# A change to a kernel

A Trainium2 kernel in raw Bass. Each change is traced through the code before it is run; then its result is given, and at the end why.

## The inputs

From the reference program:

~~~python
D_MODEL = 1024
BATCH = 1
SEQ = 256
DEPTH = 2
DEC_BATCH = 8
DEC_SEQ = 1
PAST_LEN = 2048
PAGE_SIZE = 128
D_A = D_MODEL // 2
D_B = D_MODEL // 2
CONV_A = 3
CONV_B = 31
D_IN = 3 * D_A + 2 * D_B
POOL_WINDOWS = (2, 4, 8, 16)
N_POOL = len(POOL_WINDOWS)
POOL_GROUP = D_MODEL // N_POOL
POOL_CTX = max(POOL_WINDOWS) - 1
D_FF = 2816
N_EXPERTS = 8
TOP_K = 2
D_FF_EXPERT = 3584
MOE_BLOCK = 128
N_EVEN = (DEPTH + 1) // 2
N_ODD = DEPTH // 2
EPS = 1e-6
kernel_name = "hybrid_conv_pool_moe_adaln_step"
_drawn_inputs = setup_inputs
def setup_inputs(seed: int = 0) -> dict:
    key = jax.random.key(seed)
    ks = jax.random.split(key, 32)
    f32 = jnp.float32
    nrm = lambda k, s, sc: jax.random.normal(k, s, f32) * sc
    D = D_MODEL
    return {
        "x_prompt": nrm(ks[0], (BATCH, SEQ, D), 1.0),
        "x_sample": nrm(ks[1], (DEC_BATCH, DEC_SEQ, D), 1.0),
        "state_a": nrm(ks[2], (N_EVEN, DEC_BATCH, CONV_A - 1, D_A), 1.0),
        "state_b": nrm(ks[3], (N_EVEN, DEC_BATCH, CONV_B - 1, D_B), 0.5),
        "state_c": nrm(ks[4], (N_ODD, DEC_BATCH, POOL_CTX, D), 1.0),
        "c_prompt": nrm(ks[5], (BATCH, D), 1.0),
        "c_sample": nrm(ks[6], (DEC_BATCH, D), 1.0),
        "w_ada": nrm(ks[7], (DEPTH, D, 6 * D), 0.5 * D ** -0.5),
        "b_ada": nrm(ks[8], (DEPTH, 6 * D), 0.02),
        "norm_mix": 1.0 + nrm(ks[9], (DEPTH, D), 0.02),
        "norm_ffn": 1.0 + nrm(ks[10], (DEPTH, D), 0.02),
        "norm_out": 1.0 + nrm(ks[11], (D,), 0.02),
        "w_in": nrm(ks[12], (N_EVEN, D, D_IN), D ** -0.5),
        "w_conv_a": nrm(ks[13], (N_EVEN, CONV_A, D_A), CONV_A ** -0.5),
        "w_conv_b": nrm(ks[14], (N_EVEN, CONV_B, D_B), CONV_B ** -0.5),
        "b_conv_b": nrm(ks[15], (N_EVEN, D_B), 0.02),
        "ln_b_g": 1.0 + nrm(ks[16], (N_EVEN, D_B), 0.02),
        "ln_b_b": nrm(ks[17], (N_EVEN, D_B), 0.02),
        "w_out": nrm(ks[18], (N_EVEN, D_A + D_B, D), (D_A + D_B) ** -0.5),
        "w_ffn_gate": nrm(ks[19], (N_EVEN, D, D_FF), D ** -0.5),
        "w_ffn_up": nrm(ks[20], (N_EVEN, D, D_FF), D ** -0.5),
        "w_ffn_down": nrm(ks[21], (N_EVEN, D_FF, D), D_FF ** -0.5),
        "w_pool": nrm(ks[22], (N_ODD, N_POOL, POOL_GROUP, POOL_GROUP), POOL_GROUP ** -0.5),
        "pool_scale": 1.0 + nrm(ks[23], (N_ODD, D), 0.1),
        "w_router": nrm(ks[24], (N_ODD, D, N_EXPERTS), D ** -0.5),
        "b_router": nrm(ks[25], (N_ODD, N_EXPERTS), 0.01),
        "w_exp_gate": nrm(ks[26], (N_ODD, N_EXPERTS, D, D_FF_EXPERT), D ** -0.5),
        "w_exp_up": nrm(ks[27], (N_ODD, N_EXPERTS, D, D_FF_EXPERT), D ** -0.5),
        "w_exp_down": nrm(ks[28], (N_ODD, N_EXPERTS, D_FF_EXPERT, D), D_FF_EXPERT ** -0.5),
    }
def setup_inputs(seed=0):
    import zlib
    import numpy as np
    out = dict(_drawn_inputs(seed))
    spreads = {}
    factors = {'norm_out': 22.027,
     'b_conv_b': 8.0,
     'ln_b_g': 24.739,
     'ln_b_b': 27.187,
     'norm_ffn': 5.357,
     'pool_scale': 9.843,
     'b_router': 8.0}
    for name, (base, spread) in spreads.items():
        noise = np.random.default_rng([zlib.crc32(name.encode()), seed]).standard_normal(out[name].shape)
        drawn = base * np.exp(spread * noise) if base else spread * noise
        out[name] = __import__('jax').numpy.asarray(drawn.astype(out[name].dtype))
    for name, factor in factors.items():
        out[name] = (out[name] * factor).astype(out[name].dtype)
    return out
~~~

## The kernel

This version passes the check below. Parts that the changes do not touch are left out, as marked.

~~~python
from contextlib import ExitStack
import concourse.bass as bass
from concourse import mybir
F32 = mybir.dt.float32
I32 = mybir.dt.int32
ALU = mybir.AluOpType
ACT = mybir.ActivationFunctionType
ENG = mybir.EngineType
AX_X = mybir.AxisListType.X
P = 128
D = 1024
DT = D // P
NP = 256
NS = 8
NT = NP + NS
# ... lines 16 to 19 left out
WINDOWS = (2, 4, 8, 16)
# ... lines 21 to 23 left out
NE = 8
# ... lines 25 to 27 left out
UNIT = 2048
RING = 14
BLK = 512
KH = 2
GRP = 32
WIDE = 160
SMALL = 64
BOTH = WIDE + SMALL
CAPS = (WIDE, SMALL)
FITS = (96, 32)
ROLES = ("large", "small")
MOST = {"large": WIDE // GRP, "small": SMALL // GRP}
VARIANTS = (("narrow", (3, 2)), ("tiny", (3, 1)), ("slim", (5, 1)), ("mid", (5, 2)))
TINY, SLIM = 0, 2
RANK_AT = (0, 6, 1, 7, 2, 4, 3, 5)
PAIRS = NE // 2
QUAD = 4
SPAN = DFE // QUAD
SPLIT = ((0, 512), (QUAD * 512, 384))
GMAX = BOTH // GRP
DQ = D // QUAD
# ... lines 49 to 56 stand in the diff
TILES = ((0, P), (P, P), (NP, NS))
IN_ORDER = (4, 3, 1, 2, 0)
FFN_STEPS = -(-DFF // BLK)
SUPER = 4 * BLK
SUPERS = 6 * D // SUPER
def ada_steps(layer, sb):
    return [("ada", layer, sb, k) for k in range(DT)] + [("turn", layer, sb)]
def schedule():
    steps = [("cond",), ("ada", 0, 0, 0), ("x", 0), ("x", 1), ("x", 2), ("x", 3), ("ada", 0, 0, 1), ("x", 4), ("x", 5),
             ("x", 6), ("x", 7), ("ada", 0, 0, 2), ("params",), ("ada", 0, 0, 3), ("ada", 0, 0, 4), ("norm0",),
             ("ada", 0, 0, 5), ("states",), ("ada", 0, 0, 6), ("ada", 0, 0, 7), ("turn", 0, 0)]
    for i, blk in enumerate(IN_ORDER):
        steps.append(("in", blk))
        if i in (1, 3):
            late = ada_steps(0, 1 + i // 2)
            steps += late[:DT]
        elif i in (2, 4):
# ... lines 74 to 76 left out
    steps += late[:2] + [("ssq", 1)] + late[2:6] + [("gate", 0), ("up", 0), ("new_ab",), ("gate", 1), ("up", 1)] + late[6:8]
    late = late[8:] + ada_steps(1, 1)
    for i in range(2, FFN_STEPS):
        steps += [("gate", i)] + late[:1] + [("up", i)] + late[1:3]
# ... lines 81 to 83 left out
    steps += [("state_c",), ("down", 0), ("down", 1)] + late[:2] + [("ssq", 2)] + late[2:]
    return steps
def pair_loads():
    starts, at = [], 0
    for role, kind, half in PHASES:
        for i in DOWN_LOADS[half] if kind == "down" else range(DT):
            size = DOWN_PARTS[i] * D if kind == "down" else QUAD * SPLIT[half][1]
            starts.append((role, kind if kind == "down" else f"{kind}{half}", i, at, size))
            at += size
    assert at % (RING * UNIT) == 0 and len(starts) == PAIR_LOADS
    return starts, at
LOADS, PAIR_SPAN = pair_loads()
def loads_before(end):
    at = end - RING * UNIT
    if at > 0:
        return sum(start < at for _, _, _, start, _ in LOADS)
    return -sum(start - PAIR_SPAN >= at for _, _, _, start, _ in LOADS)
def ffn_tiles(i):
    return range(4 * i, min(4 * i + 4, FT))
def weight_stream(w_ada, w_in, w_out, w_gate, w_up, w_down, w_pool):
    units = []
    def block(w, c0, cols=BLK):
        rows = w.shape[0] // P
        for k0 in range(0, rows, 4):
            kn = min(4, rows - k0)
            units.append((w[k0 * P:(k0 + kn) * P, c0:c0 + cols].rearrange("(k p) n -> p k n", p=P), kn, cols))
    for step in schedule():
        if step[0] == "ada":
            _, layer, sb, k = step
            units.append((w_ada[layer][k * P:(k + 1) * P, sb * SUPER:(sb + 1) * SUPER]
                          .rearrange("p (k n) -> p k n", k=4), 4, BLK))
        elif step[0] in ("in", "down"):
            block({"in": w_in, "down": w_down}[step[0]][0], step[1] * BLK)
        elif step[0] == "out":
            block(w_out[0][step[2] * DA:(step[2] + 1) * DA, :], step[1] * BLK)
        elif step[0] in ("gate", "up"):
            c0 = step[1] * BLK
# ... lines 121 to 128 stand in the diff
OUT0_BANKS = (3, 4, 5, 0, 6, 7, 2, 1)
def step_of(g, groups, most):
    return 1 + most - groups if g == groups - 1 else 1
def columns_of(role, g):
    return WIDE - (g + 1) * GRP if role == "large" else WIDE + g * GRP
def bank_uses():
    u = []
    turn = [0]
    def tiles(labels):
        for label in labels:
            u.append((label, turn[0] % 6))
            turn[0] += 1
    for step in schedule():
        if step[0] == "cond":
            u.append(("cond", 0))
        elif step[0] == "params":
# ... lines 145 to 163 left out
        elif step[0] == "down":
            tiles(f"down{4 * step[1] + t}" for t in range(4))
        elif step == ("ssq", 2):
            tiles(["ssq2"])
        elif step[0] in ("gate", "up"):
            tiles(f"{step[0]}{t}" for t in ffn_tiles(step[1]))
        elif step[0] in ("ln_sum", "ln_ssq"):
# ... lines 171 to 184 left out
def build(nc, x_prompt, x_sample, state_a, state_b, state_c, c_prompt, c_sample, w_ada, b_ada, norm_mix,
# ... lines 186 to 190 left out
    UNITS0 = len(units)
    SLOT0 = -UNITS0 % RING
    plan, bank_total = bank_uses()
    with ExitStack() as ctx:
        def sb(name, shape, dt=F32):
            return ctx.enter_context(nc.sbuf_tensor(name, shape, dt))
        def sem(name):
            return ctx.enter_context(nc.semaphore(name))
        bank = [ctx.enter_context(nc.psum_tensor(f"bank{b}", [P, 512], F32)) for b in range(8)]
        filled = [sem(f"bank{b}_filled") for b in range(8)]
        emptied = [sem(f"bank{b}_emptied") for b in range(8)]
        ring = sb("ring", [P, RING, UNIT])
        ring_loaded = [sem(f"ring{s}_loaded") for s in range(RING)]
        expert_loaded = [sem(f"expert{s}_loaded") for s in range(LOAD_SEMS)]
        ring_used = sem("ring_used")
        ROWS = sb("ROWS", [P, 3072])
        HT = sb("HT", [P, DT * NT])
        BIG = sb("BIG", [P, FT * NT])
        MIX = sb("MIX", [P, 4224])
        xT = sb("xT", [P, DT, NT])
        def cut(region, at, *dims):
# ... lines 212 to 214 left out
            v = region[:, at:at + n]
# ... lines 216 to 247 left out
        h_rows = cut(ROWS, 0, 3, D)
        xg = cut(HT, 0, DT, BOTH)
        sil = cut(MIX, 0, MOST["large"], 512)
        out_rows = cut(MIX, 0, GMAX, DQ)
        slot_row = cut(MIX, 2560, BOTH)
        hid_t = sb("hid_t", [P, 3328])
        new_c_rows = cut(hid_t, 0, 2, D)
        COND = sb("COND", [P, 2444])
# ... lines 256 to 260 left out
        before = cut(COND, 1220, P)
# ... lines 262 to 265 left out
        hidT = {("large", 0): [cut(hid_t, g * 512, 512) for g in range(MOST["large"])],
                ("large", 1): [cut(hid_t, 2560 + g * 384, 384) if g < 2 else cut(MIX, 2784 + (g - 2) * 384, 384)
                               for g in range(MOST["large"])],
                ("small", 0): [cut(COND, g * 512, 512) for g in range(MOST["small"])],
                ("small", 1): [cut(COND, 1024 + g * 384, 384) for g in range(MOST["small"])]}
        pick = [cut(MIX, 3936, BOTH), cut(HT, DT * BOTH, BOTH), cut(COND, 1792, BOTH)]
# ... lines 272 to 274 left out
        place = [cut(BIG, (2 * NE + g) * NT, NT) for g in range(GMAX - 1)] + [cut(COND, 1792 + BOTH, NT)]
# ... lines 276 to 279 left out
        y_rows = h_rows
# ... lines 281 to 284 left out
        count = sb("count", [P, 16])
# ... lines 286 to 288 left out
        slot_i = sb("slot_i", [P, 4 * MOST["large"]], I32)
        slot_col = sb("slot_col", [P, 2, 2, MOST["large"]])
# ... lines 291 to 323 left out
        flag = sb("flag", [P, 2 * NE + 1], I32)
        pm_rows = nc.dram_tensor("pm_rows", [2 * NE, NT], F32).ap()
        s = {}
        def on(name):
            if name not in s:
                s[name] = sem(name)
            return s[name]
# ... lines 331 to 347 left out
        def head(i):
            w, here = WINDOWS[i], slice(2 * i, 2 * i + 2)
            first = bufs[i % 2][:, here, 16:16 + w - 1]
            return nc.vector.scalar_tensor_tensor(first, first, float(w), share[:, 0:w - 1].unsqueeze(1).to_broadcast([P, 2, w - 1]),
                                          ALU.mult, ALU.mult)
        def difference(i):
            w, here = WINDOWS[i], slice(2 * i, 2 * i + 2)
            return nc.vector.scalar_tensor_tensor(diff[:, here, 0:NP], bufs[i % 2][:, here, 16:], 1.0 / w, hT[:, here, 0:NP],
                                          ALU.mult, ALU.subtract)
        def each_pair(eng, kind, tag, ps, body):
# ... lines 358 to 363 left out
            with nc.body(loop, valid_engines=[kind]):
                turn_back = eng.mark_branch_hint_location()
                j = nc.snap(step, min_val=0, max_val=PAIRS - 1)
                form = eng.value_load(flag[0:1, bass.ds(ps * PAIRS + j, 1)], min_val=0, max_val=3)
# ... lines 368 to 370 left out
            for name, groups in VARIANTS:
# ... lines 372 to 374 left out
                with nc.body(f"{tag}_{name}", valid_engines=[kind]):
                    if name != "narrow":
                        turn_back = eng.mark_branch_hint_location()
                    body(ps * PAIRS + j, j, groups)
# ... lines 379 to 387 left out
        def _(sp):
            sp.dma_start(c_rows[0:1, :], c_prompt).then_inc(on("c_loaded"), 16)
            sp.dma_start(c_rows[1:NC, :], c_sample).then_inc(on("c_loaded"), 16)
            def weights(n):
                src, kn, cols = units[n]
                if n >= RING:
                    sp.wait_ge(ring_used, n - RING + 1)
                dst = ring[:, (n + SLOT0) % RING, 0:kn * cols].rearrange("p (k n) -> p k n", k=kn)
                sp.dma_start(dst, src).then_inc(ring_loaded[n % RING], 16)
            weights(0)
            sp.dma_start(x_rows[:, 0:2, :], x_prompt[0].rearrange("(t p) d -> p t d", p=P)).then_inc(on("x_loaded"), 16)
            sp.dma_start(x_rows[0:NS, 2, :], x_sample[:, 0, :]).then_inc(on("x_loaded"), 16)
            weights(1)
            sp.dma_start(bada_rows[0:96, :], b_ada.rearrange("l (t p) -> (l t) p", p=P)).then_inc(on("vec_loaded"), 16)
            sp.dma_start(conv_b_rows[0:KB * CT, :], w_conv_b[0].rearrange("k (t p) -> (k t) p", p=P)).then_inc(on("vec_loaded"), 16)
            sp.dma_start(conv_a_rows[0:KA * CT, :], w_conv_a[0].rearrange("k (t p) -> (k t) p", p=P)).then_inc(on("vec_loaded"), 16)
            at = 0
            for v in (norm_mix.rearrange("l (t p) -> (l t) p", p=P), norm_ffn.rearrange("l (t p) -> (l t) p", p=P),
# ... lines 406 to 409 left out
                sp.dma_start(vec_rows[at:at + n, :], v).then_inc(on("vec_loaded"), 16)
                at += n
            weights(2)
            weights(3)
            weights(4)
            sp.dma_start(state_b_rows[0:120, :, :], state_b[0].rearrange("b k d -> (b k) d").rearrange("(s p) d -> p s d", p=120)).then_inc(on("states_loaded"), 16)
            sp.dma_start(state_a_rows[0:2 * NS, :], state_a[0].rearrange("b k d -> (b k) d")).then_inc(on("states_loaded"), 16)
            for n in range(5, UNITS0):
                weights(n)
            gate_v = w_exp_gate[0].rearrange("e (k p) f -> e k p f", p=P)
            up_v = w_exp_up[0].rearrange("e (k p) f -> e k p f", p=P)
            split1 = SPLIT[1][0]
            down_0 = w_exp_down[0][:, 0:split1, :].rearrange("e (j p i) d -> e j p (i d)", j=QUAD, p=P)
            down_1 = w_exp_down[0][:, split1:DFE, :].rearrange("e (j p i) d -> e j p (i d)", j=QUAD, p=P)
            ring_flat = ring[:].rearrange("p s n -> p (s n)")
# ... lines 425 to 431 stand in the diff
                    if kind == "down":
                        src = down_0[e, i // 2, :, (i % 2) * size:(i % 2 + 1) * size] if i < 8 else down_1[e, i - 8]
                    else:
                        c0, _ = SPLIT[int(kind[-1])]
                        src = (gate_v if kind[0] == "g" else up_v)[e, i, :, c0:c0 + size]
# ... lines 437 to 443 stand in the diff
                return sp.value_load(flag[0:1, bass.ds(i + NE, 1)], min_val=0, max_val=NE - 1)
            pair_units([0], 0, first=True)
            with sp.Fori(1, PAIRS) as i:
                pair_units([expert_at(i * 2), expert_at(i * 2 + 1)], i * PAIR_LOADS)
            passes = sp.value_load(flag[0:1, 2 * NE:2 * NE + 1], min_val=1, max_val=2)
            with sp.If(passes == 2):
                with sp.Fori(0, PAIRS) as i:
                    pair_units([expert_at(i * 2), expert_at(i * 2 + 1)], (i + PAIRS) * PAIR_LOADS)
                sp.wait_ge(on("small_out_done"), 2 * PAIRS)
            sp.wait_ge(on("small_out_done"), PAIRS)
            sp.dma_start(out_gain, norm_out.unsqueeze(0).to_broadcast([P, D])).then_inc(on("out_gain_loaded"), 16)
            for t in range(3):
                n = TILES[t][1]
                sp.wait_ge(on("y_made"), 2 * t + 2)
                dst = y_sample[:, 0, :] if t == 2 else y_prompt[0, t * P:(t + 1) * P, :]
                sp.dma_start(dst, y_rows[0:n, t, :]).then_inc(on("y_stored"), 16)
            sp.wait_ge(on("y_stored"), 3 * 16)
        @block.gpsimd
        def _(pool):
# ... lines 463 to 497 left out
            for j in range(QUAD):
                here, half = slot_i[j * GRP:(j + 1) * GRP, :], 2 * MOST["large"]
                link(g.iota(here[:, 0:half], [[CAPS[0], 2], [GRP, MOST["large"]]], base=GRP, channel_multiplier=-1))
                link(g.iota(here[:, half:2 * half], [[CAPS[1], 2], [GRP, MOST["large"]]], base=1, channel_multiplier=1))
            link(g.iota(count_i[:], [[1, 16]], base=1, channel_multiplier=0))
            g.tensor_copy(slot_col[:].rearrange("p r a b -> p (r a b)"), slot_i[:])
            link(g.tensor_copy(count[:], count_i[:]))
# ... lines 505 to 541 left out
            g.memset(h_rows[:, 2, :], 0.0).then_inc(on("rows_cleared"), 1)
            pool.wait_ge(filled[plan["pool7"][0]], plan["pool7"][1])
            g.iota(slot_row[:, 0:WIDE].bitcast(I32), [[-1, WIDE]], base=WIDE, channel_multiplier=0).then_inc(on("slots_i"), 1)
            g.iota(slot_row[:, WIDE:BOTH].bitcast(I32), [[1, SMALL]], base=1, channel_multiplier=0).then_inc(on("slots_i"), 1)
# ... lines 546 to 548 left out
        def _(act):
# ... lines 550 to 555 left out
            def wait_bank(label):
                b, n = plan[label]
                act.wait_ge(filled[b], n)
                return bank[b]
# ... lines 560 to 568 left out
            for d in range(1, DT, 2):
                empty(f"x{d}", a.activation(xT[:, d, :], wait_bank(f"x{d}")[:, 0:NT], ACT.Copy))
# ... lines 571 to 594 left out
            for j in range(2):
                src = wait_bank(f"state_b{j}")[:, 0:480].rearrange("p (t b k) -> p t b k", t=2, b=NS)
                for t in range(2):
                    ins = a.activation(st_b[:, 2 * j + t, :, 0:KB - 1], src[:, t], ACT.Copy)
# ... lines 599 to 602 left out
            for t in range(CT):
                src = wait_bank("state_a")[:, 0:64].rearrange("p (t b k) -> p t b k", t=CT, b=NS)
                ins = a.activation(st_a[:, t, :, 0:KA - 1], src[:, t], ACT.Copy)
# ... lines 606 to 608 left out
            def ada_copy(layer, sb):
# ... lines 610 to 613 left out
                empty(label, a.activation(ada_part, wait_bank(label)[:], ACT.Copy))
# ... lines 615 to 620 left out
            for step in steps[steps.index(("in", IN_ORDER[0])):]:
# ... lines 622 to 633 left out
                elif step[1] == 1:
                    for t in range(CT):
                        label = f"in1_{t}"
                        empty(label, a.activation(a_c[:, t, :], wait_bank(label)[:, 0:NT], ACT.Copy))
# ... lines 638 to 654 left out
            def store_new_ab():
                for i, (label, rows, dst) in enumerate((
# ... lines 657 to 659 left out
                    empty(label, a.activation(new_rows[0:rows, i, :], wait_bank(label)[0:rows, :], ACT.Copy))
# ... lines 661 to 663 left out
            for i in range(FFN_STEPS):
                for t in ffn_tiles(i):
                    empty(f"gate{t}", a.activation(hid0[:, t, :], wait_bank(f"gate{t}")[:, 0:NT], ACT.Silu))
# ... lines 667 to 672 left out
            for j in range(2):
                src = wait_bank(f"state_c{j}")[:, 0:480].rearrange("p (t b k) -> p (t b) k", t=4, b=NS)
                dst = st_c[:, 4 * j:4 * j + 4].rearrange("p t b k -> p (t b) k")
                empty(f"state_c{j}", a.activation(dst, src, ACT.Copy))
# ... lines 677 to 679 left out
            shifts(2)
            ada_copy(1, 2)
            squares(3)
            root_mean(3)
            shifts(3)
            for j in range(2):
                label = f"new_c_prompt{j}"
                empty(label, a.activation(new_c_rows[0:CTX, 0, j * 512:(j + 1) * 512], wait_bank(label)[0:CTX, :], ACT.Copy))
            def rows(t):
                n = TILES[t][1]
                for h in range(2):
                    label = f"rows{t}{h}"
                    empty(label, a.activation(h_rows[0:n, t, h * 512:(h + 1) * 512], wait_bank(label)[0:n, :], ACT.Copy))
            rows(0)
            rows(1)
            act.wait_ge(on("centred_logits"), 1)
# ... lines 696 to 709 stand in the diff
                        cols = SPLIT[half][1]
                        for g in range(n):
# ... lines 712 to 717 stand in the diff
                    ins = a.activation(out_rows[:, i:i + n, :], bank[OUT_BANKS["large"][i // 2]][:, 0:n * DQ]
                                       .rearrange("p (t n) -> p t n", t=n), ACT.Copy)
                ins.then_inc(on("large_rows_ready"), 1)
                act.wait_ge(on("small_out_done"), p + 1)
                n, at = groups[1], MOST["large"]
                a.activation(out_rows[:, at:at + n, :], bank[OUT_BANKS["small"][0]][:, 0:n * DQ]
                             .rearrange("p (t n) -> p t n", t=n), ACT.Copy).then_inc(on("small_rows_ready"), 1)
            for j in range(2):
                landed(f"new_c_prompt{j}")
                landed(f"new_c_sample{j}")
            act.dma_start(new_c_prompt[0, 0], new_c_rows[0:CTX, 0, :]).then_inc(on("new_stored"), 16)
# ... lines 729 to 734 stand in the diff
                act.dma_start(dst.rearrange("p e n -> p (e n)"),
                              spread.to_broadcast([P, NE * NT])).then_inc(on("tables_spread"), 16)
            act.wait_ge(on("flags_ready"), 1)
            passes = act.value_load(flag[0:1, 2 * NE:2 * NE + 1], min_val=1, max_val=2)
            with act.Fori(0, passes) as ps:
                each_pair(act, ENG.Activation, "act", ps, pair_scalar)
            a.preload_act_table_set("natural_log_exp_and_others")
            for t in range(3):
                n = TILES[t][1]
                for h in range(2):
                    act.wait_ge(on("y_turned"), 2 * t + h + 1)
                    ins = a.activation(sil[0:n, 2 * t + h - (t == 2), :], bank[TAIL_BANKS[2 * t + h]][0:n, :], ACT.Square,
                                       scale=ROOT_MEAN, accum_out=out_ssq[0:n, t, h:h + 1])
                    link(ins)
                    if h == 0:
                        link(a.activation(out_ssq[0:n, t, 0:1], out_ssq[0:n, t, 0:1], ACT.Identity, bias=eps[0:n, :]))
# ... lines 751 to 755 left out
        def _(dve):
# ... lines 757 to 762 left out
            def wait_bank(label):
                b, n = plan[label]
                dve.wait_ge(filled[b], n)
                return bank[b]
# ... lines 767 to 770 left out
            dve.sem_inc(on("x_updated"), DT)
# ... lines 772 to 782 left out
            def add_ada(layer, sb):
                n = SUPERS * layer + sb + 1
                label = f"turn{layer}_{sb}"
                here = slice(16 * sb, 16 * sb + 16)
                src = wait_bank(label)[:].rearrange("p (f j c) -> p j f c", f=4, j=4)[:, :, :, 0:NC]
                empty(label, v.tensor_tensor(mod[:, layer, here, :].rearrange("p (j f) c -> p j f c", j=4), src,
                                             bada[:, layer, here].rearrange("p (j f) -> p j f", j=4).unsqueeze(3)
# ... lines 790 to 812 left out
            v.reciprocal(share[:], count[:])
# ... lines 814 to 899 left out
            for i in range(FFN_STEPS):
                for t in ffn_tiles(i):
                    label = f"up{t}"
                    src = wait_bank(label)
                    gb, gn = plan[f"gate{t}"]
# ... lines 905 to 919 left out
            block_residual("down", 2, gate_of(1))
# ... lines 921 to 1004 left out
            v.tensor_copy(flag[:], flag_f[:]).then_inc(on("flags_ready"), 1)
# ... lines 1006 to 1013 left out
            def pick_matrix(p):
                for t in range(3):
                    for r, here in enumerate((slice(0, WIDE), slice(WIDE, BOTH))):
                        ins = v.tensor_scalar(pick[t][:, here], slot_row[:, here], pos_tab[:, t, bass.ds(p * 2 + r, 1)], None,
# ... lines 1018 to 1024 left out
            dve.wait_ge(on("flags_ready"), 1)
            passes = dve.value_load(flag[0:1, 2 * NE:2 * NE + 1], min_val=1, max_val=2)
            def blocks_of(prod, cols):
                return prod.rearrange("p (j b i) -> p j i b", j=QUAD, b=GRP)
            def pair_vector(p, j, groups):
                for r, (role, n) in enumerate(zip(ROLES, groups)):
                    i = j * 2 + r
                    for g in range(n):
                        v.scalar_tensor_tensor(place[r * MOST["large"] + g], posb[:, bass.ds(i, 1), :].rearrange("p o n -> p (o n)"),
                                               slot_col[:, r, bass.ds(pass_now[0], 1), g:g + 1].rearrange("p a b -> p (a b)"),
                                               wgtb[:, bass.ds(i, 1), :].rearrange("p o n -> p (o n)"),
                                               ALU.is_equal, ALU.mult).then_inc(on("place_ready"), step_of(g, n, MOST[role]))
                dve.wait_ge(on("gathered"), p * 4 + 4)
                pick_matrix(p + 1)
                for s in range(2):
                    for role, n in zip(ROLES, groups):
                        most, half = MOST[role], HALVES[role][s]
                        cols = SPLIT[half][1]
                        for g in range(n):
                            dve.wait_ge(on(f"{role}_silu"), p * 2 * most + (s * most + g + 1))
                            dve.wait_ge(on(f"{role}_up_done"), p * 2 * most + (s * most + g + 1))
                            here, prod = hidT[role, half][g], bank[GATE_BANKS[role][g]][:, 0:cols]
                            v.tensor_tensor(prod, prod, here, ALU.mult).then_inc(on(f"{role}_hid"), step_of(g, n, most))
                            dve.wait_ge(on(f"{role}_hid"), p * 2 * most + (s * most + g + 1))
                            v.transpose(here, blocks_of(prod, cols)).then_inc(on(f"{role}_hidT"), step_of(g, n, most))
                dve.wait_ge(on("large_out_done"), p + 1)
                n = min(2, groups[0] - 2)
                v.tensor_copy(out_rows[:, 2:2 + n, :], bank[OUT_BANKS["large"][1]][:, 0:n * DQ]
                              .rearrange("p (t n) -> p t n", t=n)).then_inc(on("large_rows_ready"), 1)
                for h in range(2):
                    for i in range(QUAD):
                        dve.wait_ge(on("scattered"), p * DT + (h * QUAD + i + 1))
                        residual(2 * i + h, bank[PLACE_BANKS[h][i]], gate_of(3)).then_inc(on("x_updated"), 1)
                dve.wait_ge(on("x_updated"), p * DT + 2 * DT)
# ... lines 1059 to 1063 left out
            with dve.Fori(0, passes) as ps:
# ... lines 1065 to 1067 left out
            for t in range(3):
                n = TILES[t][1]
                dve.wait_ge(on("y_root"), t + 1)
                for h in range(2):
                    here = slice(h * 512, (h + 1) * 512)
                    v.scalar_tensor_tensor(y_rows[0:n, t, here], bank[TAIL_BANKS[2 * t + h]][0:n, :], out_root[0:n, t, 1:2],
                                           out_gain[0:n, here], ALU.mult, ALU.mult).then_inc(on("y_made"), 1)
        @block.tensor
        def _(pe):
            t_ = nc.tensor
            next_unit = [0]
            def claim(label):
# ... lines 1080 to 1082 left out
                return bank[b]
            def fill(label, ins):
                ins.then_inc(filled[plan[label][0]], 1)
            def unit():
                n = next_unit[0]
                next_unit[0] += 1
                pe.wait_ge(ring_loaded[n % RING], 16 * (n // RING + 1))
                src, kn, cols = units[n]
                return ring[:, (n + SLOT0) % RING, 0:kn * cols].rearrange("p (k n) -> p k n", k=kn)
            def frees(ins):
                if next_unit[0] > 1:
                    ins.then_inc(ring_used, 1)
            def turn(out, in_, rows):
                return t_.transpose(out, in_, ident[0:rows, 0:rows])
# ... lines 1097 to 1131 left out
            def column_sums(label, src, ready=None):
                b = claim(label)
                for t in range(CT):
                    if ready:
                        pe.wait_ge(on(ready), t + 1)
                    ins = t_.matmul(b[:, 0:NT], ones[:], src[:, t, :], start=(t == 0), stop=(t == CT - 1))
                fill(label, ins)
            def squares_sum(n):
                b = claim(f"ssq{n}")
                if n == 3:
                    for d in range(DT):
                        pe.wait_ge(on("sq_ready"), n * DT + d + 1)
                        ins = t_.matmul(b[:, 0:NT], ones[:], sq[:, d, :], start=(d == 0), stop=(d == DT - 1))
                elif n:
                    pe.wait_ge(on("squares_added"), n)
                    ins = t_.matmul(b[:, 0:NT], ones[:], sq[:, 0, :], start=True, stop=True)
                else:
                    pe.wait_ge(on("sq_ready"), DT)
                    for d in range(DT):
                        ins = t_.matmul(b[:, 0:NT], ones[:], sq[:, d, :], start=(d == 0), stop=(d == DT - 1))
                fill(f"ssq{n}", ins)
            def ada(layer, sb, k):
                label = f"acc{layer}_{sb}"
                b = claim(label) if k == 0 else bank[plan[label][0]]
                w = unit()
                for j in range(4):
                    ins = t_.matmul(b[32 * j:32 * j + 32, :], csT[:, k, :], w[:, j, :],
                                    start=(k == 0), stop=(k == DT - 1), skip_group_check=True)
                    if j == 0:
                        frees(ins)
                if k == DT - 1:
                    fill(label, ins)
            def ada_turn(layer, sb):
# ... lines 1165 to 1167 left out
                for f in range(4):
                    ins = t_.transpose(b[:, f * P:(f + 1) * P], ada_part[:, f * P:(f + 1) * P], ident[:])
                fill(label, ins)
            banks_of = {}
            def gemm_unit(labels, src, k0, k_tiles, ready=None, k_outer=False):
# ... lines 1173 to 1177 left out
                for f, k in pairs:
# ... lines 1179 to 1183 left out
                    ins = t_.matmul(banks_of[label][:, 0:NT], w[:, k, f * P:(f + 1) * P], src(k0 + k),
                                    start=(k0 + k == 0), stop=(k0 + k == k_tiles - 1))
                    if f == 0 and k == 0:
                        frees(ins)
# ... lines 1188 to 1202 left out
            def hid0_ready(k):
                bk, n = plan[f"up{k}"]
# ... lines 1205 to 1211 left out
            def new_ab():
                pe.wait_ge(on("up_a_ready"), 1)
                pe.wait_ge(on("up_b_ready"), 1)
                for label, src in (("new_a_prompt", up_a[:, :, NP:]), ("new_a_sample", st_a[:, :, :, KA - 1]),
# ... lines 1216 to 1218 left out
                    for t in range(CT):
                        ins = t_.transpose(b[0:n, t * P:(t + 1) * P], src[:, t, :], ident[:])
                    fill(label, ins)
            for step in schedule():
# ... lines 1223 to 1252 left out
                elif kind in ("gate", "up"):
                    gemm([f"{kind}{t}" for t in ffn_tiles(step[1])], h_tile, DT,
                         h_ready(1) if (kind, step[1]) == ("gate", 0) else None)
# ... lines 1256 to 1263 left out
                elif kind == "down":
                    gemm([f"down{4 * step[1] + f}" for f in range(4)], hid_tile, FT, None if step[1] else hid0_ready)
            def new_c(what, c0, n):
                for j in range(2):
                    label = f"new_c_{what}{j}"
                    b = claim(label)
                    for t in range(4):
                        ins = t_.transpose(b[0:n, t * P:(t + 1) * P], hT[:, 4 * j + t, c0:c0 + n], ident[:])
                        if (what, j, t) == ("prompt", 0, 0):
                            ins.then_inc(ring_used, 1)
# ... lines 1274 to 1278 left out
            for d in range(DT):
# ... lines 1280 to 1283 left out
                for k in range(2):
                    ins = t_.matmul(b[:, 0:NT], w[:, 2 * g + k, (d % 2) * P:(d % 2 + 1) * P], diff[:, 2 * g + k, :],
                                    start=(k == 0), stop=(k == 1))
                    if d == 0 and k == 0:
                        frees(ins)
# ... lines 1289 to 1292 left out
            def keep_on(times):
                for _ in range(times):
                    t_.matmul(bank[0][:, 0:P], ident[:], ones[:], start=True, stop=True, skip_group_check=True)
# ... lines 1296 to 1301 left out
            for k in range(DT):
                pe.wait_ge(on("h_ready"), 3 * DT + k + 1)
                ins = t_.matmul(b[0:NE, 0:NT], router[:, k, :], hT[:, k, :], start=(k == 0), stop=(k == DT - 1))
            fill("logits_t", ins)
            def rows(t):
                c0, n = TILES[t]
                for h in range(2):
                    label = f"rows{t}{h}"
                    b = claim(label)
                    for k in range(4):
                        ins = t_.transpose(b[0:n, k * P:(k + 1) * P], hT[:, 4 * h + k, c0:c0 + n], ident[:])
# ... lines 1313 to 1323 left out
            b = claim("positions")
            t_.matmul(b[:, 0:3 * NE], before[:], mask[:].rearrange("p t e -> p (t e)"), start=True, stop=False,
                      skip_group_check=True)
            for r in range(3):
                n = 3 - r
                ins = t_.matmul(b[:, (r + 1) * NE:4 * NE].rearrange("p (a e) -> p a e", a=n), ones[:],
                                mask[:, r, :].unsqueeze(1).to_broadcast([P, n, NE]), start=False, stop=(r == 2),
                                skip_group_check=True)
            fill("positions", ins)
            pe.wait_ge(emptied[0], bank_total[0])
            keep_on(10)
            pe.wait_ge(on("pm_ready"), 1)
            b = claim("turned")
            for t, (c0, n) in enumerate(TILES):
                ins = turn(b[0:2 * NE, c0:c0 + n], pm_sorted[0:n, t, :], n)
            fill("turned", ins)
# ... lines 1340 to 1360 stand in the diff
                def load(parts):
                    n = next_load[0]
                    next_load[0] += 1
                    _, _, _, start, size = LOADS[n]
                    at = start % (RING * UNIT)
                    pe.wait_ge(expert_loaded[n % LOAD_SEMS], p * 64 + 16 * (n // LOAD_SEMS + 1))
                    return n, ring_flat[:, at:at + size].rearrange("p (k n) -> p k n", k=parts)
                def bank_free(role, kind, s, g):
                    most = MOST[role]
                    if kind == "up":
# ... lines 1371 to 1382 stand in the diff
                        n, w = load(QUAD)
                        if (role, kind, s) == ("large", "gate", 0) and k % 2 == 0:
                            pe.wait_ge(on("xg_ready"), p * 4 + (k // 2 + 1))
                        for g in range(groups):
                            if k == 0:
                                bank_free(role, kind, s, g)
                            c0 = columns_of(role, g)
                            for i in range(QUAD):
                                ins = t_.matmul(bank[GATE_BANKS[role][g]][i * GRP:(i + 1) * GRP, 0:cols],
                                                xg[:, k, c0:c0 + GRP], w[:, :, i * cols // QUAD:(i + 1) * cols // QUAD],
                                                start=(k == 0), stop=(k == DT - 1))
                                if n and g == 0 and i == 0:
# ... lines 1395 to 1406 stand in the diff
                        for jj in range(parts):
                            c0 = (2 * u + jj if half == 0 else 3 * (u - 8) + jj) * GRP
                            for g in range(groups):
                                b = bank[OUT_BANKS[role][g // 2]]
                                for i in range(QUAD):
                                    ins = t_.matmul(b[i * GRP:(i + 1) * GRP, (g % 2) * DQ:(g % 2 + 1) * DQ],
                                                    hidT[role, half][g][:, c0:c0 + GRP], w[:, jj, i * DQ:(i + 1) * DQ],
                                                    start=bool(first and jj == 0 and g % 2 == 0),
                                                    stop=bool(last and jj == parts - 1), skip_group_check=True)
                                    if jj == 0 and g == 0 and i == 0:
# ... lines 1417 to 1447 stand in the diff
                c0, n = TILES[t]
                for k in rows:
                    ins = t_.transpose(bank[TAIL_BANKS[2 * t + h]][0:n, k * P:(k + 1) * P], xT[:, 4 * h + k, c0:c0 + n],
                                       ident[:])
                return ins
            for first, rows in enumerate(((0, 2), (1, 3))):
                pe.wait_ge(on("x_updated"), passes * (PAIRS * DT) + (first + 1) * QUAD)
                for t in range(2):
                    for h in range(2):
                        ins = turn_back(t, h, rows)
                        if first:
                            ins.then_inc(on("y_turned"), 1)
            pe.wait_ge(on("samples_added"), passes * PAIRS)
            for h in range(2):
                turn_back(2, h, range(4)).then_inc(on("y_turned"), 1)
_INS = ['x_prompt', 'x_sample', 'state_a', 'state_b', 'state_c', 'c_prompt', 'c_sample', 'w_ada', 'b_ada', 'norm_mix',
# ... lines 1464 to 1468 left out
def kernel(**inputs):
# ... lines 1470 to 1483 left out
    return tuple(r.results[0][f"out_{i}_dram"] for i in range(len(_OUTS)))
~~~

## The check

Each version is built for the chip and then run in the instruction-level simulator with its race detector on. The run must end, and the outputs must be finite and agree with the reference within bounds. A version can fail by a data race, a semaphore race, a deadlock, NaN or inf, wrong values, a read of memory that it has not written, or a refusal by the build. The simulator fills memory that was never written with NaN and refuses most reads of bytes that still belong to an earlier tile.

## Change 1, to the kernel above

~~~diff
--- before.py
+++ after.py
@@ -49,8 +49,8 @@
 DOWN_PARTS = (2, 2, 2, 2, 2, 2, 2, 2, 3, 3, 3, 3)
 DOWN_UNITS = len(DOWN_PARTS)
 HALVES = {"large": (0, 1), "small": (1, 0)}
-PHASES = tuple((role, kind, HALVES[role][f])
-               for kind, f in (("gate", 0), ("up", 0), ("gate", 1), ("up", 1), ("down", 0), ("down", 1)) for role in ROLES)
+PHASES = tuple((role, kind, HALVES[role][f]) for f in range(2) for role in ROLES for kind in ("gate", "up")) + tuple(
+    (role, "down", HALVES[role][f]) for f in range(2) for role in ROLES)
 DOWN_LOADS = (range(0, 8), range(8, DOWN_UNITS))
 PAIR_LOADS = 2 * (4 * DT + DOWN_UNITS)
 LOAD_SEMS = PAIR_LOADS // 4
@@ -121,8 +121,8 @@
             block((w_gate if step[0] == "gate" else w_up)[0], c0, min(BLK, DFF - c0))
     units.append((w_pool[0].rearrange("g (k p) n -> p (g k) n", p=P), 8, 256))
     return units
-GATE_BANKS = {"large": (0, 1, 2, 3, 4), "small": (5, 6)}
-OUT_BANKS = {"large": (0, 1, 2), "small": (7,)}
+GATE_BANKS = {"large": (0, 1, 4, 5, 6), "small": (2, 3)}
+OUT_BANKS = {"large": (4, 5, 6), "small": (7,)}
 GATHER_BANKS = (0, 1, 2, 3)
 PLACE_BANKS = ((0, 1, 2, 3), (4, 5, 6, 7))
 TAIL_BANKS = (0, 1, 2, 3, 4, 5)
@@ -425,7 +425,7 @@
             def pair_units(experts, base, first=False):
                 for n, (role, kind, i, start, size) in enumerate(LOADS):
                     at = start % (RING * UNIT)
-                    if first and n == DT:
+                    if first and n == 2 * DT:
                         sp.wait_ge(on("flags_ready"), 1)
                         experts.append(expert_at(1))
                     e = experts[ROLES.index(role)]
@@ -437,7 +437,9 @@
                     end = start + size
                     if n + 1 < PAIR_LOADS and LOADS[n + 1][:3] == ("small", "gate0", 0):
                         end += LOADS[n + 1][4]
-                    if (role, kind, i) != ("small", "gate0", 0):
+                    if first and n < RING:
+                        sp.wait_ge(ring_used, UNITS0 - (RING - 1 - n))
+                    elif (role, kind, i) != ("small", "gate0", 0):
                         sp.wait_ge(ring_used, base + (UNITS0 + loads_before(end)))
                     sp.dma_start(ring_flat[:, at:at + size], src).then_inc(expert_loaded[n % LOAD_SEMS], 16)
             def expert_at(i):
@@ -696,14 +698,12 @@
             a.activation(pr[:], lg[:], ACT.Exp).then_inc(on("exp_ready"), 1)
             act.wait_ge(on("rows_cleared"), 1)
             rows(2)
-            def take_batch(p, groups):
-                here = slice(columns_of("large", groups[0] - 1), columns_of("small", groups[1]))
+            def take_batch(p):
                 for b in GATHER_BANKS:
                     act.wait_ge(on("gathered"), p * 4 + (b + 1))
-                    src = bank[b][:, 0:2 * BOTH].rearrange("p (t n) -> p t n", t=2)[:, :, here]
-                    a.activation(xg[:, 2 * b:2 * b + 2, here], src, ACT.Copy).then_inc(on("xg_ready"), 1)
+                    src = bank[b][:, 0:2 * BOTH].rearrange("p (t n) -> p t n", t=2)
+                    a.activation(xg[:, 2 * b:2 * b + 2, :], src, ACT.Copy).then_inc(on("xg_ready"), 1)
             def pair_scalar(p, j, groups):
-                take_batch(p, groups)
                 for s in range(2):
                     for role, n in zip(ROLES, groups):
                         most, half = MOST[role], HALVES[role][s]
@@ -712,6 +712,7 @@
                             act.wait_ge(on(f"{role}_gate_done"), p * 2 * most + (s * most + g + 1))
                             a.activation(hidT[role, half][g], bank[GATE_BANKS[role][g]][:, 0:cols],
                                          ACT.Silu).then_inc(on(f"{role}_silu"), step_of(g, n, most))
+                take_batch(p + 1)
                 act.wait_ge(on("large_out_done"), p + 1)
                 for i in range(0, groups[0], 4):
                     n = min(2, groups[0] - i)
@@ -729,6 +730,7 @@
             act.dma_start(new_c_sample[0, :, CTX - 1, :], new_c_rows[0:NS, 1, :]).then_inc(on("new_stored"), 16)
             act.wait_ge(on("pmT_ready"), 1)
             act.dma_start(pm_rows, pmT[:]).then_inc(on("pm_rows_stored"), 16)
+            take_batch(0)
             act.wait_ge(on("pm_rows_stored"), 16)
             for i, dst in enumerate((posb, wgtb)):
                 spread = pm_rows[i * NE:(i + 1) * NE, :].rearrange("e n -> (e n)").unsqueeze(0)
@@ -1340,21 +1342,20 @@
             keep_on(8)
             for bk in range(7):
                 pe.wait_ge(emptied[bk], bank_total[bk])
-            pe.wait_ge(on("flags_ready"), 1)
-            passes = pe.value_load(flag[0:1, 2 * NE:2 * NE + 1], min_val=1, max_val=2)
             ring_flat = ring[:].rearrange("p s n -> p (s n)")
             L, S = MOST["large"], MOST["small"]
-            def gather(p, groups):
-                lo, hi = columns_of("large", groups[0] - 1), columns_of("small", groups[1])
+            def gather(p):
                 pe.wait_ge(on("pick_ready"), p + 1)
                 for b in GATHER_BANKS:
-                    pe.wait_ge(on("x_updated"), p * DT + (b + 1))
                     for i in range(2):
                         d = 2 * b + i
                         for t in range(3):
-                            ins = t_.matmul(bank[b][:, i * BOTH + lo:i * BOTH + hi], h_rows[:, t, d * P:(d + 1) * P],
-                                            pick[t][:, lo:hi], start=(i == 0 and t == 0), stop=(t == 2), skip_group_check=True)
+                            ins = t_.matmul(bank[b][:, i * BOTH:(i + 1) * BOTH], h_rows[:, t, d * P:(d + 1) * P], pick[t][:],
+                                            start=(i == 0 and t == 0), stop=(t == 2), skip_group_check=True)
                     ins.then_inc(on("gathered"), 1)
+            gather(0)
+            pe.wait_ge(on("flags_ready"), 1)
+            passes = pe.value_load(flag[0:1, 2 * NE:2 * NE + 1], min_val=1, max_val=2)
             def pair_tensor(p, j, groups):
                 next_load = [0]
                 count = dict(zip(ROLES, groups))
@@ -1371,12 +1372,10 @@
                         pe.wait_ge(on(f"{role}_silu"), p * 2 * most + (s * most + g + 1))
                     elif s:
                         pe.wait_ge(on(f"{role}_hidT"), p * 2 * most + (g + 1))
-                    elif role == "small":
-                        pe.wait_ge(on("x_updated"), p * DT + DT)
-                    elif g < 4:
-                        pe.wait_ge(on("xg_ready"), p * 4 + (g + 1))
                     else:
-                        pe.wait_ge(on("x_updated"), p * DT + 5)
+                        pe.wait_ge(on("x_updated"), p * DT + (GATE_BANKS[role][g] + 1))
+                        if GATE_BANKS[role][g] in GATHER_BANKS:
+                            pe.wait_ge(on("xg_ready"), p * 4 + (GATE_BANKS[role][g] + 1))
                 def expand(role, kind, s):
                     cols, groups = SPLIT[HALVES[role][s]][1], count[role]
                     for k in range(DT):
@@ -1395,12 +1394,15 @@
                                     ins.then_inc(ring_used, 1)
                             if k == DT - 1:
                                 ins.then_inc(on(f"{role}_{kind}_done"), step_of(g, groups, MOST[role]))
-                def down(role, s):
+                def down(role, s, between={}):
                     groups, most, half = count[role], MOST[role], HALVES[role][s]
                     pe.wait_ge(on(f"{role}_hidT"), p * 2 * most + 2 * most)
                     if role == "small":
                         pe.wait_ge(emptied[7], bank_total[7])
+                        pe.wait_ge(on("x_updated"), p * DT + DT)
                     for u in DOWN_LOADS[half]:
+                        if u in between:
+                            between[u]()
                         parts = DOWN_PARTS[u]
                         n, w = load(parts)
                         first, last = u == DOWN_LOADS[half][0] and not s, u == DOWN_LOADS[half][-1] and s
@@ -1417,31 +1419,39 @@
                                         ins.then_inc(ring_used, 1)
                     if s:
                         ins.then_inc(on(f"{role}_out_done"), 1)
-                gather(p, groups)
-                for s in range(2):
-                    for kind in ("gate", "up"):
-                        for role in ROLES:
-                            expand(role, kind, s)
+                def place_part(role, h, frees=False):
+                    groups = count[role]
+                    for g in range(groups):
+                        at = g + (L if role == "small" else 0)
+                        for i in range(QUAD):
+                            ins = t_.matmul(bank[PLACE_BANKS[h][i]][:, 0:NT],
+                                            out_rows[i * GRP:(i + 1) * GRP, at, h * P:(h + 1) * P],
+                                            place[at][i * GRP:(i + 1) * GRP, :], start=(role == "large" and g == 0),
+                                            stop=(role == "small" and g == groups - 1))
+                            if frees and g == 0 and i == 0:
+                                ins.then_inc(ring_used, 1)
+                            if role == "small" and g == groups - 1:
+                                ins.then_inc(on("scattered"), 1)
+                def next_gather():
+                    pe.wait_ge(on("small_hidT"), p * 2 * S + 2 * S)
+                    gather(p + 1)
+                def place_large_first_half():
+                    pe.wait_ge(on("place_ready"), p * GMAX + GMAX)
+                    pe.wait_ge(on("large_rows_ready"), p * 2 + 2)
+                    pe.wait_ge(on("xg_ready"), (p + 1) * 4 + 4)
+                    place_part("large", 0)
                 for s in range(2):
                     for role in ROLES:
-                        down(role, s)
-                pe.wait_ge(on("place_ready"), p * GMAX + GMAX)
-                pe.wait_ge(on("large_rows_ready"), p * 2 + 2)
-                for h in range(2):
-                    for role in ROLES:
-                        for g in range(count[role]):
-                            if (h, role, g) == (0, "small", 0):
-                                pe.wait_ge(on("small_rows_ready"), p + 1)
-                            at = g + (L if role == "small" else 0)
-                            for i in range(QUAD):
-                                ins = t_.matmul(bank[PLACE_BANKS[h][i]][:, 0:NT],
-                                                out_rows[i * GRP:(i + 1) * GRP, at, h * P:(h + 1) * P],
-                                                place[at][i * GRP:(i + 1) * GRP, :], start=(role == "large" and g == 0),
-                                                stop=(role == "small" and g == count["small"] - 1))
-                                if (h, role, g, i) == (0, "large", 0, 0):
-                                    ins.then_inc(ring_used, 1)
-                                if role == "small" and g == count["small"] - 1:
-                                    ins.then_inc(on("scattered"), 1)
+                        for kind in ("gate", "up"):
+                            expand(role, kind, s)
+                down("large", 0, {DOWN_LOADS[0][2]: next_gather})
+                down("small", 0)
+                down("large", 1)
+                down("small", 1, {DOWN_LOADS[0][2]: place_large_first_half})
+                pe.wait_ge(on("small_rows_ready"), p + 1)
+                place_part("small", 0)
+                place_part("large", 1, frees=True)
+                place_part("small", 1)
             with pe.Fori(0, passes) as ps:
                 each_pair(pe, ENG.PE, "pe", ps, pair_tensor)
             def turn_back(t, h, rows):
~~~

### Trace

1. Hunks in order.
 - `PHASES`: new load order. Touches `LOADS`, ring offsets.
 - `GATE_BANKS` large (0,1,4,5,6), small (2,3); `OUT_BANKS` large (4,5,6), small (7).
 - SP: the `flags_ready` wait moves to n = 16; new `ring_used` waits for n < 14 of the first pair.
 - ACT: `take_batch` copies all 224 columns; `take_batch(p + 1)` follows the Silus; `take_batch(0)` precedes the table DMAs.
 - PE: `gather` covers all columns and loses its `x_updated` wait; `gather(0)` precedes the flag load.
 - PE: `bank_free`, `down` with `between`, `place_part`, new step order in the pair.

2. Does any load wrap past the ring end (14 × 2048 = 28672 elements)?
 - Large gate0 and up0 are 16 × 2048: load 14 starts at 28672, offset 0, and the pair of phases ends at 32768, offset 4096.
 - Small gate1 and up1 are 16 × 1536 = 24576, ending at offset 28672.
 - Large gate1 and up1 end at 24576. Small gate0 starts there, crosses exactly after two loads, and with up0 ends at 24576 + 32768 = 57344 = 2 × 28672.
 - Downs: 8 × 2048 + 4 × 3072 = 28672 for large 0 plus small 1, then 4 × 3072 + 8 × 2048 = 28672.
 - No load straddles, and the assert on the span holds. There are still 88 loads.

3. Does PE consume in `LOADS` order? Its loop `for s ... for role ... for kind` runs expand as large gate, large up, small gate, small up. The downs run large 0, small 0, large 1, small 1 in s. Both match `PHASES`. `LOAD_SEMS` = 22, so each semaphore gets 4 × 16 = 64 per pair. At most about 19 loads fit in the ring, so loads n and n + 22 cannot be in flight together.

4. Is the new first-pair wait enough? `SLOT0 = -UNITS0 % RING` puts unit UNITS0-14+n in slot n. Loads 0 to 13 are 2048 each and fill slot n exactly. Freeing that unit needs `ring_used` ≥ UNITS0-13+n, which is `UNITS0 - (RING - 1 - n)`. At n = 14, `end` = 30720, at = 2048, so `loads_before` gives 1: load 0 freed. Correct.
 - The lookahead before small gate0 still sits on the load just before it (large up1, k = 7).
 - Expert 1 is first needed at n = 16, which is where `expert_at(1)` now stands.

5. Are ring increments still 88 per pair? Each load but the first frees its predecessor, giving 87. `place_part("large", 1, frees=True)` adds one after the last small down load. The `between` calls contain no load. PE waiting on load n has freed up to n-2, and SP needs space only a ring back, so no cycle appears.

6. Gate banks at pair start. `x_updated` starts at 8 from `dve.sem_inc(on("x_updated"), DT)`, so p*8 + bank + 1 means that the previous pair's residual on that bank has been issued and completed. Residuals go over banks 0 to 7 in order. Banks 0 to 3 also wait `xg_ready` p*4 + bank + 1, which follows ACT's read of the gathered bank. Later s = 1 gates wait `hidT`; ups wait `silu`. The last group's `step_of` tops each half up to `most`.

7. Can `gather(p + 1)` overwrite a live bank?
 - It runs before u = 2 in `down("large", 0)`, after `large_hidT` at p*2L + 2L and `small_hidT` at p*2S + 2S. These close all product reads in banks 0 to 3.
 - Tiny (3,1) does not use bank 3 for gates. Its previous residual is covered because large g = 2 uses bank 4 and waits p*8 + 5. ACT's earlier copy of bank 3 is covered by `xg_ready` p*4 + 4 at k = 6.
 - Down meanwhile writes banks 4 to 6, disjoint.

8. Are OUT banks 5 and 6 free in narrow, where bank 5 gets no gate wait? `down` waits all `large_hidT` of pair p, which DVE increments only after its own wait `x_updated` p*DT + 2*DT closing the previous pair. So every residual read is done. Bank 7 additionally waits `x_updated` p*DT + DT and `emptied[7]`.

9. Is `pick(p + 1)` valid? DVE waits `gathered` p*4 + 4, already reached in pair p-1, then writes it. PE waits `pick_ready` p+2. `pick_matrix(p + 2)` waits `gathered` (p+1)*4 + 4. Pick[0] lies at MIX 3936, above hidT's end 2784 + 3 × 384 = 3936; pick[1] at HT 1792 is above xg; pick[2] at COND 1792 is above small hidT.
 - In the last pair a surplus batch is gathered. Its pick is made by a call that already existed, with the full column range written, and its xg is never multiplied. The width of `pos_tab` is left out.

10. xg overwritten too soon? `take_batch(p + 1)` waits `gathered` after all expands. The Trainium skill's TensorE page says MATMULs start and complete in program order, so every xg read is finished. For `gather`, 2 × 224 = 448 columns fit a 512-column bank. The single `start` per bank clears all four quadrants, and the second half's first matmul overwrites on clear bits, as the Trainium skill's PSUM page states.

11. The place sequence. `place_large_first_half` waits `place_ready` p*7 + 7, `large_rows_ready` p*2 + 2 and `xg_ready` (p+1)*4 + 4, so ACT is out of banks 0 to 3. Small h = 0 then waits `small_rows_ready`. Large h = 1 writes banks 4 to 7, whose ACT and DVE reads those two row semaphores cover. `scattered` receives four increments for h = 0, then four for h = 1, in DVE's order. Down's bank 7 does not intersect the open accumulations in 0 to 3.

12. Does the pair deadlock? ACT finishes Silus, then waits `gathered` for p+1; PE reaches that gather needing only hidT, which DVE makes. ACT then waits `large_out_done`, issued at the end of `down("large", 1)`, before the place wait in `down("small", 1)`. DVE also waits only `large_out_done` there. The final ACT `small_out_done` comes after the place insertion. No cycle.

13. Start-up: can `take_batch(0)` block the tables? ACT waits `gathered`, PE waits `pick_ready` 1, so DVE must make pick 0 without waiting for `tables_spread`, which ACT issues later. The call making pick 0 and DVE's table wait are among left-out lines, so this order is unseen. What is printed points one way: pick uses `slot_row` and `pos_tab`, while `posb` and `wgtb` are used only by place. PE's `gather(0)` follows the `emptied` waits for banks 0 to 6, and banks 0 to 3 lie inside that set.
 - h_rows and old hT: ACT writes xg only after PE's gather, after PE's last hT transposes. For DVE, flags precede its `pick_matrix` definition, so pick comes after its hT use on the printed order.

14. The tail: SP's `out_gain` DMA waits `small_out_done`. That increment is after the in-pair wait for the surplus `xg_ready`, so the surplus xg copies and pick reads are finished, wherever `out_gain` lies. `y_rows` shares h_rows, but y writes follow `y_root`, after the last gather.

15. Weighing: no printed line yields a fault. The riskiest new access is the early gather into banks 0 to 3, closed by the two `hidT` waits and, before reuse by place, by `xg_ready` (p+1)*4 + 4. The residual risk is a start-up deadlock through the unseen DVE order. The forecast is that the version passes.

Verdict before the run: it passes the check (chance of passing: 82 in 100).

### Result

The version passed the check. It also gave the right result on a Trainium2 chip.

## Why change 1 passed

A near version failed with a data race:

~~~text
PsumBankConflict: PSUM bank conflict (core 0): PE WRITE(bank1) and the earlier Activation READ(bank1) both use PSUM bank 1, partitions 0-31, and nothing orders them: the earlier instruction is Activation instruction #155 and engine PE is only synchronized with Activation instructions through #154.
Prior Instruction I-2245 : ACT Activation wait:S[gathered]>=2 out=[dt.float32@HT_set+448:[[2112, 128], [1, 448]]] in=[dt.float32@bank1_set:[[512, 128], [1, 448]], 0, 1, 0] func=ActivationFunctionType.Copy  update:S[xg_ready]++1
[cut]
~~~

From that version to this one:

~~~diff
--- before.py
+++ after.py
@@ -1375,4 +1375,6 @@
                     else:
                         pe.wait_ge(on("x_updated"), p * DT + (GATE_BANKS[role][g] + 1))
+                        if GATE_BANKS[role][g] in GATHER_BANKS:
+                            pe.wait_ge(on("xg_ready"), p * 4 + (GATE_BANKS[role][g] + 1))
                 def expand(role, kind, s):
                     cols, groups = SPLIT[HALVES[role][s]][1], count[role]
~~~

The easiest place to break is the first pair's gate matmul into bank 1. `gather(0)` fills banks 0 to 3, `take_batch(0)` on ACT reads them, and `GATE_BANKS["large"]` then reuses banks 0 and 1. `x_updated` cannot order this: `dve.sem_inc(on("x_updated"), DT)` starts it at 8, so the wait for 2 is already met.

The line that keeps it right is `pe.wait_ge(on("xg_ready"), p * 4 + (GATE_BANKS[role][g] + 1))`. The near version lacks exactly this wait. Its message names ACT's copy of bank 1 (`S[gathered]>=2`, output at HT+448, so b = 1 of `take_batch(0)`) against a PE write to bank 1, with PE synchronized through #154 only. At k = 0 `expand` waits `xg_ready` for 1, which covers bank 0 alone; g = 1 then writes bank 1.

Other uses have cover without the line: small's banks 2 and 3 come after large's k = 6 wait for 4, and later pairs come after `place_large_first_half`, which waits `(p + 1) * 4 + 4`.

The deciding rule, from the message and the Trainium skill's PSUM page, is that two engines must be ordered on one bank and quadrant. The kernel before the change had it through `elif g < 4:` and its `xg_ready` wait.

The trace in hindsight. The forecast was right. Step 6 decided it: it pairs each gate bank 0 to 3 with the `xg_ready` wait that follows ACT's read. Step 15 names a different access, the early gather, as the riskiest.

Step 8 is false in "its own wait `x_updated` p*DT + 2*DT closing the previous pair". That value closes pair p itself; the previous pair's wait is (p - 1)*DT + 2*DT = p*DT + DT. The conclusion holds by DVE's order.

Step 12's "needing only hidT" leaves out that `gather(p + 1)` also waits `pick_ready` p + 2. DVE calls `pick_matrix(p + 1)` before its hidT work, so the step's conclusion stands.

Step 13 rested on left-out lines for the making of pick 0, and step 9 left the width of `pos_tab` open; the pass settles both for this input.

To carry over. When a batch is gathered ahead into PSUM banks that the next matmuls reuse, check that each bank's first rewrite waits for the other engine's copy of that very bank, in the first trip as well, where a pre-incremented semaphore already satisfies its wait.
